# A change to a kernel

A Trainium2 kernel in raw Bass. Each change is traced through the code before it is run; then its result is given, and at the end why.

## The inputs

From the reference program:

~~~python
D_MODEL = 1024
BATCH = 1
SEQ = 256
DEPTH = 2
DEC_BATCH = 1
DEC_SEQ = 64
PAST_LEN = 512
CHUNK = 64
EPS = 1e-6
NEG_INF = -1e30
POOL_WINDOWS = (2, 4, 8, 16)
POOL_GROUPS = 4
POOL_GROUP_DIM = D_MODEL // 8
POOL_WIDTH = POOL_GROUPS * POOL_GROUP_DIM
POOL_HIST = 16 - 1
SWA_HEADS = 8
SWA_KV_HEADS = 2
SWA_HEAD_DIM = 64
SWA_GROUP = SWA_HEADS // SWA_KV_HEADS
SWA_WIDTH = SWA_HEADS * SWA_HEAD_DIM
SWA_KV_WIDTH = SWA_KV_HEADS * SWA_HEAD_DIM
WINDOW = 128
WINDOW_CHUNKS = WINDOW // CHUNK
BAND = WINDOW + CHUNK
NUM_BUCKETS = 32
MAX_DISTANCE = 128
MLA_HEADS = 8
MLA_NOPE_DIM = 64
MLA_ROPE_DIM = 32
MLA_QK_DIM = MLA_NOPE_DIM + MLA_ROPE_DIM
MLA_V_DIM = 64
MLA_Q_LORA = 384
MLA_KV_LORA = 256
MLA_WIDTH = MLA_HEADS * MLA_V_DIM
ROPE_THETA = 10000.0
Q_BLOCK = 128
N_BRANCH = 3
D_FF = -(-8 * D_MODEL // (3 * 256)) * 256
OFF_SWA_Q = POOL_WIDTH
OFF_SWA_K = OFF_SWA_Q + SWA_WIDTH
OFF_SWA_V = OFF_SWA_K + SWA_KV_WIDTH
OFF_MLA_Q = OFF_SWA_V + SWA_KV_WIDTH
~~~

The reference program's inputs, by name, type and shape:

~~~text
x_prompt: float32 [1, 256, 1024]
x_sample: float32 [1, 64, 1024]
cache_mla_latent: float32 [2, 1, 512, 256]
cache_mla_krope: float32 [2, 1, 512, 32]
cache_swa_k: float32 [2, 1, 128, 2, 64]
cache_swa_v: float32 [2, 1, 128, 2, 64]
state_pool: float32 [2, 1, 15, 512]
rel_bias: float32 [32, 8]
norm_mix: float32 [2, 1024]
w_in: float32 [2, 1024, 5024]
pool_w: float32 [2, 4, 128, 128]
pool_scale: float32 [2, 512]
swa_q_norm: float32 [2, 64]
swa_k_norm: float32 [2, 64]
swa_sink: float32 [2, 8]
mla_q_norm: float32 [2, 384]
mla_w_qup: float32 [2, 384, 768]
mla_kv_norm: float32 [2, 256]
mla_w_kvup: float32 [2, 256, 1024]
mla_qk_q_norm: float32 [2, 96]
mla_qk_k_norm: float32 [2, 96]
w_branch_pool: float32 [2, 512, 1024]
w_branch_swa: float32 [2, 512, 1024]
w_branch_mla: float32 [2, 512, 1024]
w_out: float32 [2, 1024, 1024]
norm_ffn: float32 [2, 1024]
w_gate_up: float32 [2, 1024, 5632]
w_down: float32 [2, 2816, 1024]
~~~

## The kernel

This version passes the check below. Parts that the changes do not touch are left out, as marked.

~~~python
import math
from contextlib import ExitStack
import concourse.bass as bass
import numpy as np
from concourse import mybir
F32 = mybir.dt.float32
F32R = mybir.dt.float32r
ALU = mybir.AluOpType
ACT = mybir.ActivationFunctionType
AX = mybir.AxisListType
ds = bass.ds
DEPTH, D, SEQ, DEC, PAST = 2, 1024, 256, 64, 512
T = SEQ + DEC
KC = D // 128
DFF = 2816
FC = DFF // 128
EPS = 1e-6
CHUNK, WINDOW, BAND = 64, 128, 192
MH, QK, NOPE, ROPE = 8, 96, 64, 32
NKEY = SEQ + DEC + PAST
KP = NKEY // 2
SK = (DEC + PAST) // 2
KB = -(-NKEY // 128)
POOLS = (2, 4, 8, 16)
HIST = 15
FULLW = HIST + SEQ + HIST + DEC
MSCALE = 1.0 / math.sqrt(QK)
U_KV, U_KR, U_QL, U_KVK, U_KVV, U_POOL, U_SK, U_SV, U_SQ, U_PW, U_QUP, U_GATE, U_MERGE, U_OUT, U_FFN, U_DOWN = (
    0, 2, 3, 6, 7, 8, 12, 13, 14, 18, 19, 22, 46, 58, 66, 110)
NU = 132
RING = 4
LEAD = 3
EARLY = 6
WARM = 5
T_KV, T_KR, T_QL, T_POOL, T_SK, T_SV, T_SQ, T_TV, T_PY, T_Q, T_ATT, T_MERGE, T_FFN = (
    0, 2, 3, 6, 10, 11, 12, 16, 18, 22, 30, 71, 87)
NT = 131
ITEMS, SW_ITEMS = 9, 5
BR_GATES = 12
def gate_unit(g):
    return U_GATE + (g if g < BR_GATES else BR_GATES + 3 * (g - BR_GATES))
def branch_unit(b, r):
    return U_GATE + BR_GATES + 3 * r + 1 + b
def gate_tile(g):
    if g < BR_GATES:
        return T_ATT + g + (0 if g < 2 else (g - 2) // 2)
    return T_ATT + BR_GATES + SW_ITEMS + 6 * (g - BR_GATES)
def branch_tile(b, m):
    return T_ATT + BR_GATES + SW_ITEMS + 6 * (m // 2) + 1 + 2 * b + m % 2
def item_tile(i):
    return T_ATT + (4 + 3 * i if i < SW_ITEMS else BR_GATES + SW_ITEMS + 6 * (i - SW_ITEMS) + 5)
N_KV, N_Q, N_SWK, NNORM = 0, 1, 2, 3
NSTAT = NNORM + 2
C_MIX, C_FFN, C_PS, C_SWQ, C_SWK, C_MQ, C_MKV, C_GQ, C_GK, C_SINK, NPAR = 0, 8, 16, 20, 21, 22, 25, 27, 28, 29, 33
K_ONES, K_BLK, K_ID, K_TAB, K_COR, K_EPS, K_ROW, K_NEG, NCST = 0, 128, 256, 384, 704, 768, 770, 898, 962
VBLK = [(0, 128), (64, 128), (256, 128), (128, 64), (192, 64), (384, 64)]
SWA = [(0, 64, 0, None), (0, 128, 0, None), (0, 192, 0, 3), (64, 192, 1, 4), (256, 192, 2, 5)]
class Signals:
    def __init__(self, sem):
        self.x_in = [sem(f"x_in{i}") for i in range(3)]
        self.warm_zero = sem("warm_zero")
        self.par_in = sem("par_in")
        self.cst_in = sem("cst_in")
# ... lines 64 to 81 left out
        self.tile_full = sem("tile_full")
        self.tile_free = sem("tile_free")
# ... lines 84 to 135 left out
        self.pt_copied_act = sem("pt_copied_act")
        self.yp_high = sem("yp_high")
        self.ya_high = sem("ya_high")
# ... lines 139 to 157 left out
def trunk(nc, w_all, x_in, par_in, cst_in, rb_in, oh_in, lat_in, kr_in, swk_in, swv_in, hist_in,
          y_out, lat_out, kr_out, k_out, v_out, pool_out, scratch):
    base = [(nc.sbuf_base + 63) // 64 * 64]
    def at(name, shape, dt, offset):
        return nc.alloc_sbuf_tensor_at(name, shape, dt, offset=offset)
    def size(shape):
        return int(np.prod(shape[1:])) * 4
    def sb(name, shape, dt=F32):
        t = at(name, shape, dt, base[0])
        base[0] += (size(shape) + 31) // 32 * 32
        return t
    X = sb("X", [128, KC, T])
    AH = sb("AH", [128, KC, T], F32R)
    AL = sb("AL", [128, KC, T], F32R)
    raw = sb("raw", [128, RING, 1024])
    WH = sb("WH", [128, RING, 1024], F32R)
    WL = sb("WL", [128, RING, 1024], F32R)
# ... lines 175 to 187 left out
    SQ = at("SQ", [128, 4, T], F32, r0)
# ... lines 189 to 191 left out
    Kt = sb("Kt", [98, MH, NKEY])
    V = sb("V", [128, 7, 512])
    rQ = base[0]
    Q = sb("Q", [98, MH, T])
    rz = base[0]
    qw = sb("qw", [128, 2, 5, 128])
    P2 = sb("P2", [64, 512])
    base[0] = rz + 10240
    Kn = at("Kn", [128, 2, MH, QK], F32, rz)
    sqn = at("sqn", [128, 2, 512], F32, rz + 2 * MH * QK * 4)
    Vs = sb("Vs", [128, 6, 128])
    kT = sb("kT", [128, 448])
    qsr = at("qsr", [128, 4, T], F32, rQ)
    kvr = at("kvr", [128, 2, T], F32, rQ)
    qlr = at("qlr", [128, 3, T], F32, rQ + 4 * T * 4)
    Pm = at("Pm", [128, 1408], F32, rz)
    PTm = at("PTm", [128, 1408], F32, rz + 1408 * 4)
    BH = at("BH", [128, KC, T], F32R, r1)
    BL = at("BL", [128, KC, T], F32R, r1 + KC * T * 4)
# ... lines 211 to 216 left out
    G = sb("G", [128, 16, T])
    yAH = sb("yAH", [128, 8, T], F32R)
    yAL = sb("yAL", [128, 8, T], F32R)
    Ps = sb("Ps", [128, 4, BAND])
    PTs = sb("PTs", [128, 512])
# ... lines 222 to 240 left out
    vT = at("vT", [128, 448], F32, o)
# ... lines 242 to 259 left out
    psum = nc.alloc_psum_tensor("psum", [128, 8, 512], F32)
    s = Signals(nc.alloc_semaphore)
    raw_ready = [nc.alloc_semaphore(f"raw_ready{i}") for i in range(RING)]
    DVE_STEPS, POOL_STEPS = 40, 10
    def tbank(t):
        return 4 + t % 4
    def kbank(kb):
        return 4 + 2 * (kb % 2)
    def key0(kb):
        return min(kb * 128, NKEY - 128)
    def col(c, l, rows=slice(0, 128), n=1):
        return par[rows, ds(l * NPAR + c, n)]
    ones = cst[:, K_ONES:K_ONES + 128]
    blk = cst[:, K_BLK:K_BLK + 128]
    ident = cst[:, K_ID:K_ID + 128]
# ... lines 275 to 278 left out
    MASKED = QK + 2
    NEG = -1e30
# ... lines 281 to 303 left out
            t = T_POOL + u - U_POOL
        elif u >= U_KVK:
            return (s.v_full if u == U_KVV else s.kn_full), l * KB + KB
        else:
            t = u
        return s.tile_full, l * NT + t + 1
    ctx = ExitStack()
    block = ctx.enter_context(nc.Block())
    @block.sync
    def _(sp):
        sp.dma_start(raw[:, 0, :], w_all[0]).then_inc(raw_ready[0], 16)
        sp.dma_start(par[:, 0:DEPTH * NPAR], par_in).then_inc(s.par_in, 16)
        sp.dma_start(rb[:], rb_in).then_inc(s.rb_in, 16)
# ... lines 317 to 321 left out
        for i in range(1, EARLY):
            for q in range(RING):
# ... lines 324 to 328 left out
                if n < 8:
                    if n == 0:
                        sp.wait_ge(s.brel_copied, 1)
                    sp.dma_start(scratch.rearrange("h (q r) -> h q r", r=257)[n:n + 1, :, 0:255],
                                 brel[n:n + 1, None, 0:255].to_broadcast([1, 64, 255])).then_inc(s.brel_out, 16)
                    continue
                n -= 8
# ... lines 336 to 338 left out
                src = scratch[n, 63:63 + 64 * 256].rearrange("(q r) -> q r", q=64)[:, 0:BAND]
                sp.dma_start(bias[t % 2 * 64:t % 2 * 64 + 64, 2 * kv + t // 2, :], src).then_inc(s.bias_in, 16)
        with sp.Fori(EARLY, DEPTH * NU // RING) as i:
            for q in range(RING):
# ... lines 343 to 356 left out
    def _(pe):
        mm = nc.tensor.matmul
        def products(out, slot, c0, cols, high, low, first, last):
            mm(out, WH[:, slot, c0:c0 + cols], high, start=first, stop=False)
            mm(out, WH[:, slot, c0:c0 + cols], low, start=False, stop=False)
            return mm(out, WL[:, slot, c0:c0 + cols], high, start=False, stop=last)
        def open_tile(l, t):
            if T_POOL <= t < T_POOL + 4:
                pe.wait_ge(s.v_ready if t % 2 else s.kn_ready, l * KB + KB - (1 if t < T_POOL + 2 else 0))
            elif t >= 4:
                pe.wait_ge(s.tile_free, l * NT + t - 3)
        def dense(l, u, t):
            open_tile(l, t)
            pe.wait_ge(s.split_ready, l * NU + u + 1)
            out = psum[:, tbank(t), 0:T]
            for k in range(KC):
                last = products(out, u % RING, k * 128, 128, AH[:, k, :], AL[:, k, :], k == 0, k == KC - 1)
            last.then_inc(s.tile_full, 1)
# ... lines 375 to 391 left out
        def stat_bank(l, idx):
            if idx >= 4:
                pe.wait_ge(s.std_ready, l * NSTAT + idx - 3)
            return idx % 4
        def stat_one(l, n, sem, value, mat, rows, sq, width):
            b = stat_bank(l, n + 1)
            pe.wait_ge(sem, value)
            mm(psum[0:rows, b, 0:width], mat, sq, start=True, stop=True).then_inc(s.stat_full, 1)
        def stat_mix(l, which):
            b = stat_bank(l, 0 if which == 0 else NSTAT - 1)
            pe.wait_ge(s.cst_in, 16)
            pe.wait_ge(s.brel_copied, 1)
            pe.wait_ge(s.sq_used, 16 * l + 8 * which + 8)
            mm(psum[:, b, 0:T], ones, ssum[:], start=True, stop=True).then_inc(s.stat_full, 1)
        def turn_rope(l):
            for kb in range(KB):
                last = nc.tensor.transpose(psum[:, 3, kb * ROPE:(kb + 1) * ROPE],
                                           krT[64:96, key0(kb):key0(kb) + 128], ident[64:96, 64:96])
            last.then_inc(s.kr_turned, 1)
# ... lines 411 to 452 left out
        def scores(l, i):
# ... lines 454 to 457 left out
                pe.wait_ge(s.stat_applied, l * NNORM + N_SWK + 1)
                pe.wait_ge(s.cache_k, 16 * l + 16)
            if i == SW_ITEMS:
                pe.wait_ge(s.tile_free, l * NT + T_Q + MH)
                pe.wait_ge(s.mask_rows, 7 * l + 7)
            if i < 5:
                k0, nk, _, _ = SWA[i]
                for tp in range(2):
                    for kv in range(2):
                        rows = slice(kv * 64, kv * 64 + 64)
                        last = mm(psum[:, kv, tp * BAND:tp * BAND + nk],
                                  qw[rows, tp, i, :],
                                  kT[rows, k0:k0 + nk], start=True, stop=True)
                last.then_inc(s.s_full, 1)
                return
            for j in range(2):
                for hq in range(2):
                    h = 2 * (i - 5) + hq
                    mm(psum[hq * 64:hq * 64 + 64, 2 + j, 0:SK], Q[0:QK, h, SEQ:T],
                       Kt[0:QK, h, SEQ + j * SK:SEQ + (j + 1) * SK], start=True, stop=True)
            for hq in range(2):
                h = 2 * (i - 5) + hq
                for b, c0, nk in ((0, 0, 128), (1, 128, 256)):
                    last = mm(psum[:, hq, c0:c0 + nk], Q[0:MASKED, h, b * 128:b * 128 + 128], Kt[0:MASKED, h, 0:nk],
                              start=True, stop=True)
            last.then_inc(s.s_full, 1)
        def turn(l, i):
            if i == 0:
                pe.wait_ge(s.mq_root, l + 1)
            pe.wait_ge(s.p_norm, l * ITEMS + i + 1)
            tr = nc.tensor.transpose
            if i < 5:
                second = SWA[i][3]
                for t in range(4):
                    last = tr(psum[:, 2, t * 128:t * 128 + 128], Ps[:, t, 0:128], ident)
                if second is not None:
                    for t in range(4):
                        last = tr(psum[0:64, 3, t * 128:t * 128 + 128], Ps[:, t, 128:192], ident)
            else:
                for hq in range(2):
                    for b in range(3):
                        tr(psum[:, hq, b * 128:b * 128 + 128], Pm[:, hq * 384 + b * 128:hq * 384 + b * 128 + 128], ident)
                for kk in range(4):
                    tr(psum[:, 2, kk * 128:kk * 128 + 128], Pm[:, 768 + kk * 128:896 + kk * 128], ident)
                last = tr(psum[:, 3, 0:128], Pm[:, 1280:1408], ident)
            last.then_inc(s.pt_full, 1)
        def values(l, i):
            t = item_tile(i)
            open_tile(l, t)
            pe.wait_ge(s.pt_copied, l * ITEMS + i + 1)
            b = tbank(t)
            if i == 0:
                pe.wait_ge(s.tile_free, l * NT + T_TV + 2)
            if i < 5:
                _, _, first, second = SWA[i]
                out = [psum[kv * 64:kv * 64 + 64, b, 0:256].rearrange("p (t q) -> p t q", t=4) for kv in range(2)]
                if second is not None:
                    pe.wait_ge(s.pt_copied_act, 7 * l + i - 1)
                for kv in range(2):
                    p1 = PTs[:, kv * 256:kv * 256 + 256].rearrange("k (t q) -> k t q", t=4)
                    last = mm(out[kv], Vs[:, first, kv * 64:kv * 64 + 64], p1, start=True, stop=second is None)
                if second is not None:
                    for kv in range(2):
                        p2 = P2[:, kv * 256:kv * 256 + 256].rearrange("k (t q) -> k t q", t=4)
                        last = mm(out[kv], Vs[0:64, second, kv * 64:kv * 64 + 64], p2, start=False, stop=True)
            else:
                pe.wait_ge(s.pt_copied_act, 7 * l + i - 1)
                if i == SW_ITEMS:
                    pe.wait_ge(s.pad_rows, l + 1)
                rows = [slice(0, 64), slice(64, 128)]
                cols = [slice((2 * (i - 5) + hq) * 64, (2 * (i - 5) + hq) * 64 + 64) for hq in range(2)]
# ... lines 529 to 540 left out
        def gate(l, g):
            dense(l, gate_unit(g), gate_tile(g))
        def branch(l, u, t, yh, yl, k0):
            pe.wait_ge(s.split_ready, l * NU + u + 1)
            for m2 in range(2):
                open_tile(l, t + m2)
                for k in range(4):
                    last = products(psum[:, tbank(t + m2), 0:T], u % RING, (4 * m2 + k) * 128, 128,
                                    yh[:, k0 + k, :], yl[:, k0 + k, :], k == 0, k == 3)
                last.then_inc(s.tile_full, 1)
        def ffn_pair(l, j, q0):
            for q in (q0, q0 + 1):
                t = T_FFN + q
                pe.wait_ge(s.tile_free, l * NT + j * 4 + (t - 3))
                pe.wait_ge(s.split_ready, l * NU + j * 4 + (U_FFN + q + 1))
                slot = (U_FFN + q) % RING
                for k in range(KC):
                    last = products(psum[:, tbank(t), 0:T], slot, k * 128, 128, AH[:, k, :], AL[:, k, :],
                                    k == 0, k == KC - 1)
                last.then_inc(s.tile_full, 1)
        pe.wait_ge(s.warm_zero, 1)
        for _ in range(WARM):
            mm(psum[:, tbank(3), 0:T], ssum[:, 0:128], ssum[:], start=True, stop=True)
        pe.wait_ge(s.rb_in, 32)
        mm(psum[0:8, 0, 0:256], rb[:], onehot[:], start=True, stop=True).then_inc(s.brel_mm, 1)
        for l in range(DEPTH):
            two_dense(l, U_KV, (tbank(T_KV), tbank(T_KV + 1)), AH, AL, s.h_ready, 16 * l, s.tile_full,
# ... lines 568 to 598 left out
                    last.then_inc(s.stat_full, 1)
            pe.wait_ge(s.tile_free, l * NT + T_SV + 1)
            pe.wait_ge(s.cache_v, 16 * l + 16)
            for half in range(2):
                t = T_TV + half
                open_tile(l, t)
                for e in range(4 * half, 4 * half + 4 - 2 * half):
                    c0, n = VBLK[e]
                    n = min(128, 448 - c0)
                    last = nc.tensor.transpose(psum[0:n, tbank(t), (e % 4) * 128:(e % 4) * 128 + 128],
                                               vT[:, c0:c0 + n], ident)
                last.then_inc(s.tile_full, 1)
            pe.wait_ge(s.std_ready, l * NSTAT + NSTAT - 1)
            for tp in range(2):
                pe.wait_ge(s.sq_swq, 4 * l + 2 * tp + 2)
                for i in range(SW_ITEMS):
                    c = 32 + 4 * i + tp
# ... lines 616 to 704 left out
    def _(act):
        A = nc.scalar.activation
        def high(l, u):
            act.wait_ge(raw_ready[u % RING], (l * (NU // RING) + u // RING + 1) * 16)
            if u >= RING:
                act.wait_ge(*used(l, u - RING))
            nc.scalar.copy(WH[:, u % RING, :], raw[:, u % RING, :]).then_inc(s.high_ready, 1)
        def norm_chunk(l, which, k, high=True, square=True):
            if high:
                act.wait_ge(s.x_ready, 16 * l + 8 * which + k + 1)
                A(AH[:, k, :], X[:, k, :], ACT.Copy, scale=col((C_MIX, C_FFN)[which] + k, l)).then_inc(s.h_high, 1)
            if square:
                if k >= 4:
                    act.wait_ge(s.sq_used, 16 * l + 8 * which + k - 3)
                A(SQ[:, k % 4, :], X[:, k, :], ACT.Square).then_inc(s.sq_ready, 1)
        def window_query(l, t):
            act.wait_ge(s.tile_free, l * NT + T_SQ + t + 1)
            A(sqw[:, t // 2, :, t % 2 * 64:t % 2 * 64 + 64], qsr[:, t, :].rearrange("p (c q) -> p c q", c=5), ACT.Square) \
                .then_inc(s.sq_swq, 1)
            A(qw[:, t // 2, :, t % 2 * 64:t % 2 * 64 + 64], qsr[:, t, :].rearrange("p (c q) -> p c q", c=5), ACT.Copy,
              scale=col(C_SWQ, l)).then_inc(s.qz_ready, 1)
        def root(l, n, rows, width, count, e=eps):
            idx = n + 1
            act.wait_ge(s.stat_full, l * NSTAT + idx + 1)
            if n == 0:
                act.wait_ge(s.rstd_ready, 2 * l + 1)
            if n >= 2:
                act.wait_ge(s.stat_applied, l * NNORM + n - 1)
            A(stdk[0:rows, n % 2, 0:width], psum[0:rows, idx % 4, 0:width], ACT.Sqrt, scale=1.0 / count,
              bias=e[0:rows]).then_inc(s.std_ready, 1)
        def rope_rows(l):
            act.wait_ge(s.kr_turned, l + 1)
            src = psum[:, 3, 0:KB * ROPE].rearrange("p (b d) -> p b d", b=KB)
            nc.scalar.copy(krn[:], src).then_inc(s.kr_rows, 1)
            A(krs[:], src, ACT.Square).then_inc(s.kr_square, 1)
        def key_square(l, kb):
            act.wait_ge(s.kn_full, l * KB + kb + 1)
            if kb >= 2:
                act.wait_ge(s.k_ssq, l * KB + kb - 1)
            A(sqn[:, kb % 2, :], psum[:, kbank(kb), :], ACT.Square).then_inc(s.k_square, 1)
        def value_copy(l, kb):
            n = 128 if kb < KB - 1 else 64
            act.wait_ge(s.v_full, l * KB + kb + 1)
            nc.scalar.copy(V[0:n, kb, :], psum[128 - n:128, kbank(kb) + 1, :]).then_inc(s.v_ready, 1)
        def key_root(l, kb):
            if kb == 0:
                act.wait_ge(s.kr_mean, l + 1)
            act.wait_ge(s.k_ssq, l * KB + kb + 1)
            A(rk[:, kb, :], ssq[:, kb, :], ACT.Sqrt, scale=1.0 / QK, bias=krm[:, 1, kb:kb + 1]).then_inc(s.k_std, 1)
        def key_columns(l, kb):
            c = 0 if kb < KB - 1 else 64
            if kb == 0:
                act.wait_ge(s.gains, l + 1)
            act.wait_ge(s.kt_full, 2 * (l * KB + kb) + 1)
            A(Kt[0:QK, 0:4, key0(kb) + c:key0(kb) + 128],
              psum[0:QK, 0, :].rearrange("p (h n) -> p h n", h=4)[:, :, c:128], ACT.Copy,
              scale=kgain[0:QK]).then_inc(s.kt_act, 1)
        def query_sine(l, h):
            act.wait_ge(s.q_turned, 8 * l + h + 1)
            nc.scalar.copy(Q[64:96, h, :], psum[96:128, tbank(T_Q + h), 0:T]).then_inc(s.q_plain, 1)
        def root_stream(l, which):
            idx = 0 if which == 0 else NSTAT - 1
            act.wait_ge(s.stat_full, l * NSTAT + idx + 1)
            A(stdk[:, 0, 0:T], psum[:, idx % 4, 0:T], ACT.Sqrt, scale=1.0 / D, bias=eps).then_inc(s.std_ready, 1)
        def gate_tanh(l, g):
            act.wait_ge(s.tile_free, l * NT + gate_tile(g) + 1)
            A(G[:, g, :], G[:, g, :], ACT.Tanh, scale=0.5).then_inc(s.gate_ready, 1)
        def softmax_exp(l, i):
            act.wait_ge(s.s_sub, l * ITEMS + i + 1)
            if i < 5:
                nk = SWA[i][1]
                A(small[:, 12:16], small[:, 8:12], ACT.Exp)
                for t in range(4):
                    ins = A(Ps[:, t, 0:nk], Ps[:, t, 0:nk], ACT.Exp, bias=small[:, 4 + t:5 + t],
                            accum_out=small[:, 16 + t:17 + t])
                ins.then_inc(s.p_ready, 1)
                return
            c = 5 * (i - SW_ITEMS)
# ... lines 783 to 786 left out
              bias=small[:, 28:29], accum_out=small[:, 12:13]).then_inc(s.p_ready, 1)
        def turned(l, i):
            if i < 2:
                return
            act.wait_ge(s.pt_full, l * ITEMS + i + 1)
            if i < SW_ITEMS:
                nc.scalar.copy(P2[:], psum[0:64, 3, :]).then_inc(s.pt_copied_act, 1)
                return
            nc.scalar.copy(PTm[:, 768:1280], psum[:, 2, :])
            nc.scalar.copy(PTm[:, 1280:1408], psum[:, 3, 0:128]).then_inc(s.pt_copied_act, 1)
        def branch_high(l, i):
            act.wait_ge(s.tile_full, l * NT + item_tile(i) + 1)
            if i < 5:
                out = yAH[:, 0:4, i * 64:i * 64 + 64]
                src = psum[:, tbank(item_tile(i)), 0:256].rearrange("p (t q) -> p t q", t=4)
            else:
                out, src = yAH[:, i - 1, :], psum[:, tbank(item_tile(i)), 0:T]
            nc.scalar.copy(out, src).then_inc(s.ya_high, 1)
        def ffn_high(l, j, f_off):
            act.wait_ge(s.fp_ready, l * FC + j * 2 + (f_off + 1))
            A(actH[:, ds(j * 2 + f_off, 1), :].rearrange("p a n -> p (a n)"), fp[:, f_off % 2, :], ACT.Copy,
              scale=0.5).then_inc(s.act_high, 1)
        def ffn_pair(l, j, p, first=False):
            for q in (2 * p, 2 * p + 1):
                if first and q == 0:
                    high(l, U_FFN + LEAD)
                    root_stream(l, 1)
                else:
                    u = U_FFN + q + LEAD
                    act.wait_ge(raw_ready[u % RING], (l * (NU // RING) + j + (u // RING + 1)) * 16)
                    act.wait_ge(s.tile_full, l * NT + j * 4 + (T_FFN + q))
                    nc.scalar.copy(WH[:, u % RING, :], raw[:, u % RING, :]).then_inc(s.high_ready, 1)
                if q == 2 * p:
                    if not (first and p == 0):
# ... lines 821 to 829 left out
        act.wait_ge(raw_ready[0], 16)
        nc.scalar.copy(WH[:, 0, :], raw[:, 0, :]).then_inc(s.high_ready, 1)
        act.wait_ge(s.par_in, 16)
        for k in range(4):
# ... lines 834 to 836 left out
        act.wait_ge(raw_ready[1], 16)
        nc.scalar.copy(WH[:, 1, :], raw[:, 1, :]).then_inc(s.high_ready, 1)
        act.wait_ge(s.x_in[2], 16)
        for k in range(2, 4):
            norm_chunk(0, 0, k, high=False)
        act.wait_ge(raw_ready[2], 16)
        nc.scalar.copy(WH[:, 2, :], raw[:, 2, :]).then_inc(s.high_ready, 1)
        for l in range(DEPTH):
            for k in range(4, KC):
# ... lines 846 to 855 left out
            if l > 0:
                act.wait_ge(s.out_k, 2 * 16 * l)
            act.dma_start(kT[:, 256:384], lay(swk_in).rearrange("a p n -> (a p) n")).then_inc(s.cache_k, 16)
            act.dma_start(vT[:, 256:384], lay(swv_in).rearrange("a p n -> (a p) n")).then_inc(s.cache_v, 16)
            root_stream(l, 0)
            high(l, 4)
# ... lines 862 to 1000 left out
    def _(dve):
        v = nc.vector
        TT, STT = v.tensor_tensor, v.scalar_tensor_tensor
        step = [0]
        def link(l, ins):
            ins.then_inc(s.dve_step, 1)
            step[0] += 1
            dve.wait_ge(s.dve_step, l * DVE_STEPS + step[0])
        def low(l, u):
            dve.wait_ge(s.high_ready, l * NU + u + 1)
            TT(WL[:, u % RING, :], raw[:, u % RING, :], WH[:, u % RING, :].bitcast(F32), ALU.subtract) \
                .then_inc(s.split_ready, 1)
        def full_tile(l, t):
            dve.wait_ge(s.tile_full, l * NT + t + 1)
            return psum[:, tbank(t), :]
        def scaled(l, t, out):
            p = full_tile(l, t)
            TT(out, p[:, 0:T], rstd[:], ALU.mult).then_inc(s.tile_free, 1)
        def norm_low(l, which, k):
            dve.wait_ge(s.h_high, 16 * l + 8 * which + k + 1)
            STT(AL[:, k, :], X[:, k, :], col((C_MIX, C_FFN)[which] + k, l), AH[:, k, :].bitcast(F32),
                ALU.mult, ALU.subtract).then_inc(s.h_ready, 1)
        def stream_rstd(l, which):
            dve.wait_ge(s.std_ready, l * NSTAT + (1 if which == 0 else NSTAT))
            v.reciprocal(rstd[:], stdk[:, 0, 0:T]).then_inc(s.rstd_ready, 1)
            dve.wait_ge(s.rstd_ready, 2 * l + which + 1)
        def recip(l, n, rows, width):
            dve.wait_ge(s.std_ready, l * NSTAT + n + 2)
            r = stdk[0:rows, n % 2, 0:width]
            link(l, v.reciprocal(r, r))
            return r
        def rope_mean(l):
            dve.wait_ge(s.kr_square, l + 1)
            v.tensor_reduce(krm[:, 0, :], krs[:], AX.X, ALU.add).then_inc(s.kr_sum, 1)
            dve.wait_ge(s.kr_sum, l + 1)
            v.tensor_scalar(krm[:, 1, :], krm[:, 0, :], 1.0 / QK, EPS, ALU.mult, ALU.add).then_inc(s.kr_mean, 1)
        def key_scale(l, kb):
            dve.wait_ge(s.k_square, l * KB + kb + 1)
            v.tensor_reduce(ssq[:, kb, :], sqn[:, kb % 2, :].rearrange("p (h d) -> p h d", h=MH), AX.X, ALU.add) \
                .then_inc(s.k_ssq, 1)
            dve.wait_ge(s.k_std, l * KB + kb + 1)
            v.reciprocal(rk[:, kb, :], rk[:, kb, :]).then_inc(s.k_recip, 1)
            dve.wait_ge(s.k_recip, l * KB + kb + 1)
            TT(Kn[:, kb % 2, :, 0:NOPE], psum[:, kbank(kb), :].rearrange("p (h d) -> p h d", h=MH),
               rk[:, kb, :, None].to_broadcast([128, MH, NOPE]), ALU.mult).then_inc(s.kn_ready, 1)
        def key_columns(l, kb):
            c = 0 if kb < KB - 1 else 64
            if kb == 0:
                dve.wait_ge(s.gains, l + 1)
            dve.wait_ge(s.kt_full, 2 * (l * KB + kb) + 2)
            v.tensor_scalar(Kt[0:QK, 4:8, key0(kb) + c:key0(kb) + 128],
                            psum[0:QK, 1, :].rearrange("p (h n) -> p h n", h=4)[:, :, c:128],
                            kgain[0:QK], None, ALU.mult).then_inc(s.kt_dve, 1)
        def merged_low(l, m):
            dve.wait_ge(s.m_high, 8 * l + m + 1)
            STT(BL[:, m, :], msum[:, m % 2, :], 0.5, BH[:, m, :].bitcast(F32), ALU.mult, ALU.subtract) \
                .then_inc(s.m_ready, 1)
        def branch_low(l, i):
            t = item_tile(i)
            dve.wait_ge(s.ya_high, l * ITEMS + i + 1)
            if i < 5:
                yh, yl = yAH[:, 0:4, i * 64:i * 64 + 64], yAL[:, 0:4, i * 64:i * 64 + 64]
                src = psum[:, tbank(t), 0:256].rearrange("p (t q) -> p t q", t=4)
            else:
                yh, yl, src = yAH[:, i - 1, :], yAL[:, i - 1, :], psum[:, tbank(t), 0:T]
            TT(yl, src, yh.bitcast(F32), ALU.subtract).then_inc(s.tile_free, 1)
        def gate_out(l, g):
            p = full_tile(l, gate_tile(g))
            TT(G[:, g, :], p[:, 0:T], rstd[:], ALU.mult).then_inc(s.tile_free, 1)
        def softmax_start(l, i):
            dve.wait_ge(s.s_full, l * ITEMS + i + 1)
            if i < 5:
                nk = SWA[i][1]
                sink = sink2[:]
                P = Ps[:, :, 0:nk]
# ... lines 1076 to 1081 left out
                v.tensor_scalar(small[:, 4:8], small[:, 24:28], -1.0, None, ALU.mult)
                TT(small[:, 8:12], sink, small[:, 24:28], ALU.subtract).then_inc(s.s_sub, 1)
                return
            if i == SW_ITEMS:
# ... lines 1086 to 1091 left out
        def softmax_end(l, i):
            dve.wait_ge(s.p_ready, l * ITEMS + i + 1)
            if i < 5:
                nk = SWA[i][1]
                P = Ps[:, :, 0:nk]
# ... lines 1097 to 1099 left out
                link(l, v.reciprocal(small[:, 20:24], small[:, 20:24]))
                TT(P, P, small[:, 20:24, None].to_broadcast([128, 4, nk]), ALU.mult).then_inc(s.p_norm, 1)
                return
            link(l, v.reciprocal(small[:, 16:21], small[:, 8:13]))
            for k, (p0, n) in enumerate(((0, 128), (384, 128), (128, 256), (512, 256), (768, 576))):
                ins = v.tensor_scalar(Pm[:, p0:p0 + n], Pm[:, p0:p0 + n], small[:, 16 + k:17 + k], None, ALU.mult)
            ins.then_inc(s.p_norm, 1)
        def mask_rows(l, n):
            rows = slice(QK, MASKED)
# ... lines 1109 to 1119 left out
            else:
                ins = v.memset(Q[rows, :, 64:256].rearrange("p h (a c) -> p h a c", a=3)[:, :, 0:3:2, :], 0.0)
            ins.then_inc(s.mask_rows, 1)
        def turned(l, i):
            dve.wait_ge(s.pt_full, l * ITEMS + i + 1)
            if i < 5:
                ins = v.tensor_copy(PTs[:], psum[:, 2, :])
            else:
                ins = v.tensor_copy(PTm[:, 0:768].rearrange("p (a n) -> p a n", a=2), psum[:, 0:2, 0:384])
            ins.then_inc(s.pt_copied, 1)
        def branch_out(l, b, m):
            p = full_tile(l, branch_tile(b, m))
            dve.wait_ge(s.gate_ready, 24 * l + 8 * b + m + 1)
            G_ = G[:, 8 * b + m, :]
            STT(G_, G_, 1.0, p[:, 0:T], ALU.add, ALU.mult).then_inc(s.tile_free, 1)
        def query_sum(l, h):
            dve.wait_ge(s.q_plain, 8 * l + h + 1)
            TT(Q[64:96, h, :], psum[64:96, tbank(T_Q + h), 0:T], Q[64:96, h, :], ALU.add).then_inc(s.tile_free, 1)
        def ffn_product(l, j, f_off):
            p = f_off % 2
            dve.wait_ge(s.ab_ready, l * FC + j * 2 + (f_off + 1))
            dve.wait_ge(s.th_ready, l * FC + j * 2 + (f_off + 1))
            STT(fp[:, p, :], fth[:, p, :], 1.0, fab[:, p, :], ALU.add, ALU.mult).then_inc(s.fp_ready, 1)
        def ffn_low(l, j, f_off):
            dve.wait_ge(s.fp_ready, l * FC + j * 2 + (f_off + 1))
            dve.wait_ge(s.act_high, l * FC + j * 2 + (f_off + 1))
            STT(actL[:, ds(j * 2 + f_off, 1), :].rearrange("p a n -> p (a n)"), fp[:, f_off % 2, :], 0.5,
                actH[:, ds(j * 2 + f_off, 1), :].rearrange("p a n -> p (a n)").bitcast(F32),
                ALU.mult, ALU.subtract).then_inc(s.act_ready, 1)
        def ffn_pair(l, j, p, first=False):
# ... lines 1150 to 1163 left out
        def first_low(u):
            dve.wait_ge(s.high_ready, u + 1)
            TT(WL[:, u, :], raw[:, u, :], WH[:, u, :].bitcast(F32), ALU.subtract).then_inc(s.split_ready, 1)
# ... lines 1167 to 1176 left out
        for l in range(DEPTH):
# ... lines 1178 to 1201 left out
            dve.wait_ge(s.ckv_high, l + 1)
            TT(ckvL[:, :, 0:T], ckv[:, :, 0:T], ckvH[:, :, 0:T].bitcast(F32), ALU.subtract).then_inc(s.ckv_ready, 1)
            scaled(l, T_QL + 1, qlr[:, 1, :])
            scaled(l, T_QL + 2, qlr[:, 2, :])
# ... lines 1206 to 1210 left out
            for q in range(10):
# ... lines 1212 to 1218 left out
                elif q < 6:
                    out = kT if q == 4 else vT
                    p = full_tile(l, T_POOL + q)
                    TT(out[:, 0:SEQ], p[:, 0:SEQ], rstd[:, 0:SEQ], ALU.mult)
                    TT(out[:, 384:448], p[:, SEQ:T], rstd[:, SEQ:T], ALU.mult).then_inc(s.tile_free, 1)
                else:
                    scaled(l, T_POOL + q, qsr[:, q - 6, :])
                if q == 0:
                    key_columns(l, KB - 1)
                    r = recip(l, N_Q, 128, T)
                    for c in range(3):
                        ins = STT(qlr[:, c, :], qlr[:, c, :], col(C_MQ + c, l), r, ALU.mult, ALU.mult)
                    ins.then_inc(s.stat_applied, 1)
                    dve.wait_ge(s.split_ready, l * NU + U_POOL + LEAD + 1)
                if q < 8:
                    low(l, U_POOL + q + 1 + LEAD)
                if 3 <= q < 7:
# ... lines 1236 to 1240 left out
                    for a, b, n in ((HIST, 0, SEQ), (2 * HIST + SEQ, SEQ, DEC)):
                        ins = STT(tR[:, g % 3, b:b + n], ws[:, a:a + n], 1.0 / POOLS[g], full[:, g, a:a + n],
                                  ALU.mult, ALU.subtract)
                    ins.then_inc(s.d_ready, 1)
                if 1 <= q < 5:
                    mask_rows(l, q - 1)
                if q == 5:
                    v.memset(V[64:128, 6, :], 0.0).then_inc(s.pad_rows, 1)
                if q == 1:
                    dve.wait_ge(s.cq_high, l + 1)
                    TT(cqL[:], qlr[:], cqH[:].bitcast(F32), ALU.subtract).then_inc(s.cq_ready, 3)
                if 5 <= q < 9:
                    g = q - 5
                    dve.wait_ge(s.d_high, 4 * l + g + 1)
                    TT(dL[:, g, :], tR[:, g % 3, :], dH[:, g, :].bitcast(F32), ALU.subtract).then_inc(s.d_low, 1)
            for half in range(2):
                p = full_tile(l, T_TV + half)
                if half == 0:
                    v.tensor_copy(Vs[:, 0:3, :], p[:, 0:384].rearrange("p (e c) -> p e c", e=3))
                    v.tensor_copy(Vs[0:64, 3, :], p[0:64, 384:512]).then_inc(s.tile_free, 1)
                else:
                    v.tensor_copy(Vs[0:64, 4:6, :], p[0:64, 0:256].rearrange("p (e c) -> p e c", e=2)) \
                        .then_inc(s.tile_free, 1)
            dve.wait_ge(s.swq_root, l + 1)
            link(l, v.reciprocal(rw[:], rw[:]))
            for g in range(4):
                dve.wait_ge(s.yp_high, 4 * l + g + 1)
                STT(yPL[:, g, :], psum[:, tbank(T_PY + g), 0:T], col(C_PS + g, l), yPH[:, g, :].bitcast(F32),
                    ALU.mult, ALU.subtract).then_inc(s.tile_free, 1)
            r = recip(l, N_SWK, 128, T)
            STT(kT[:, 0:SEQ], kT[:, 0:SEQ], col(C_SWK, l), r[:, 0:SEQ], ALU.mult, ALU.mult)
# ... lines 1272 to 1277 left out
            for h in range(MH):
                p = full_tile(l, T_Q + h)
                TT(p[64:128, 0:T], p[64:128, 0:T], tab[64:128], ALU.mult).then_inc(s.q_turned, 1)
                if h > 0:
                    query_sum(l, h - 1)
# ... lines 1283 to 1357 left out
        def link(l, ins):
            ins.then_inc(s.pool_step, 1)
            step[0] += 1
            pool.wait_ge(s.pool_step, l * POOL_STEPS + step[0])
        def sum_squares(l, which, k0=1, k1=KC):
            c = 16 * l + 8 * which
            for k in range(k0, k1):
                pool.wait_ge(s.sq_ready, c + k + 1)
                if k == 1:
                    g_.tensor_tensor(ssum[:], SQ[:, 0, :], SQ[:, 1, :], ALU.add).then_inc(s.sq_used, 2)
                else:
                    pool.wait_ge(s.sq_used, c + k)
                    g_.tensor_tensor(ssum[:], ssum[:], SQ[:, k % 4, :], ALU.add).then_inc(s.sq_used, 1)
        def low(l, u):
            pool.wait_ge(s.high_ready, l * NU + u + 1)
            g_.tensor_tensor(WL[:, u % RING, :], raw[:, u % RING, :], WH[:, u % RING, :].bitcast(F32), ALU.subtract) \
                .then_inc(s.split_ready, 1)
        def ab(l, j, p):
            pool.wait_ge(s.tile_free, l * NT + j * 4 + (T_FFN + 2 * p + 2))
            g_.tensor_tensor(fab[:, p, :], fa[:, p, :], fb[:, p, :], ALU.mult).then_inc(s.ab_ready, 1)
# ... lines 1378 to 1438 left out
def kernel(x_prompt, x_sample, cache_mla_latent, cache_mla_krope, cache_swa_k, cache_swa_v,
# ... lines 1440 to 1445 left out
    def tiles(w):
        k, m = w.shape
        return w.reshape(k // 128, 128, m // 128, 128).transpose(2, 0, 1, 3)
    def units(ts):
        n = -(-len(ts) // 8)
        out = np.zeros((8 * n, 128, 128), np.float32)
        out[:len(ts)] = ts
        return out.reshape(n, 8, 128, 128).transpose(0, 2, 1, 3).reshape(n, 128, 1024)
    def by_m(w):
        return units(tiles(w).reshape(-1, 128, 128))
# ... lines 1456 to 1487 left out
    def cols(g):
        return a32(g).reshape(-1, 128).T
    par = np.zeros((128, DEPTH, NPAR), np.float32)
    for l in range(DEPTH):
# ... lines 1492 to 1494 left out
        par[:, l, C_SWQ] = np.tile(a32(swa_q_norm[l]), 2)
        par[:, l, C_SWK] = np.tile(a32(swa_k_norm[l]), 2)
# ... lines 1497 to 1543 left out
    args = [nc.dram_tensor(k, a.shape, F32, kind="ExternalInput").ap() for k, a in arrays.items()]
    args += [nc.dram_tensor(k, shape, F32, kind="ExternalOutput").ap() for k, shape in outs.items()]
    args.append(nc.dram_tensor("scratch", (8, 64 * 257), F32, kind="Internal").ap())
# ... lines 1547 to 1558 left out
~~~

## The check

Each version is built for the chip and then run in the instruction-level simulator with its race detector on. The run must end, and the outputs must be finite and agree with the reference within bounds. A version can fail by a data race, a semaphore race, a deadlock, NaN or inf, wrong values, a read of memory that it has not written, or a refusal by the build. The simulator fills memory that was never written with NaN and refuses most reads of bytes that still belong to an earlier tile.

## Change 1, to the kernel above

~~~diff
--- before.py
+++ after.py
@@ -53,8 +53,8 @@
 NSTAT = NNORM + 2
 C_MIX, C_FFN, C_PS, C_SWQ, C_SWK, C_MQ, C_MKV, C_GQ, C_GK, C_SINK, NPAR = 0, 8, 16, 20, 21, 22, 25, 27, 28, 29, 33
 K_ONES, K_BLK, K_ID, K_TAB, K_COR, K_EPS, K_ROW, K_NEG, NCST = 0, 128, 256, 384, 704, 768, 770, 898, 962
-VBLK = [(0, 128), (64, 128), (256, 128), (128, 64), (192, 64), (384, 64)]
-SWA = [(0, 64, 0, None), (0, 128, 0, None), (0, 192, 0, 3), (64, 192, 1, 4), (256, 192, 2, 5)]
+VBLK = (0, 64, 128, 256, 320)
+SWA = [(0, 64, 0, 0, None), (0, 128, 0, 0, None), (0, 192, 0, 1, 0), (64, 192, 1, 2, 1), (256, 192, 3, 4, 2)]
 class Signals:
     def __init__(self, sem):
         self.x_in = [sem(f"x_in{i}") for i in range(3)]
@@ -195,11 +195,12 @@
     Q = sb("Q", [98, MH, T])
     rz = base[0]
     qw = sb("qw", [128, 2, 5, 128])
-    P2 = sb("P2", [64, 512])
+    P2 = sb("P2", [128, 256])
+    V2 = sb("V2", [128, 3, 128])
     base[0] = rz + 10240
     Kn = at("Kn", [128, 2, MH, QK], F32, rz)
     sqn = at("sqn", [128, 2, 512], F32, rz + 2 * MH * QK * 4)
-    Vs = sb("Vs", [128, 6, 128])
+    Vs = sb("Vs", [128, 5, 128])
     kT = sb("kT", [128, 448])
     qsr = at("qsr", [128, 4, T], F32, rQ)
     kvr = at("kvr", [128, 2, T], F32, rQ)
@@ -307,6 +308,10 @@
         else:
             t = u
         return s.tile_full, l * NT + t + 1
+    def window_out(i, tp):
+        b = tbank(item_tile(i))
+        out = psum[:, b, tp * 128:tp * 128 + 128] if SWA[i][4] is None else psum[:, (3, b)[tp], 0:128]
+        return out.rearrange("p (h q) -> p h q", h=2)
     ctx = ExitStack()
     block = ctx.enter_context(nc.Block())
     @block.sync
@@ -461,25 +466,36 @@
                 pe.wait_ge(s.tile_free, l * NT + T_Q + MH)
                 pe.wait_ge(s.mask_rows, 7 * l + 7)
             if i < 5:
-                k0, nk, _, _ = SWA[i]
+                k0, nk, _, _, _ = SWA[i]
                 for tp in range(2):
-                    for kv in range(2):
-                        rows = slice(kv * 64, kv * 64 + 64)
-                        last = mm(psum[:, kv, tp * BAND:tp * BAND + nk],
-                                  qw[rows, tp, i, :],
-                                  kT[rows, k0:k0 + nk], start=True, stop=True)
+                    for h in range(2):
+                        for kv in range(2):
+                            rows, half = slice(kv * 64, kv * 64 + 64), slice(h * 64, h * 64 + 64)
+                            last = mm(psum[half, kv, tp * BAND:tp * BAND + nk], qw[rows, tp, i, half],
+                                      kT[rows, k0:k0 + nk], start=True, stop=True)
                 last.then_inc(s.s_full, 1)
                 return
-            for j in range(2):
+            def sample():
+                for j in range(2):
+                    for hq in range(2):
+                        h = 2 * (i - 5) + hq
+                        last = mm(psum[hq * 64:hq * 64 + 64, 2 + j, 0:SK], Q[0:QK, h, SEQ:T],
+                                  Kt[0:QK, h, SEQ + j * SK:SEQ + (j + 1) * SK], start=True, stop=True)
+                return last
+            def prompt():
                 for hq in range(2):
                     h = 2 * (i - 5) + hq
-                    mm(psum[hq * 64:hq * 64 + 64, 2 + j, 0:SK], Q[0:QK, h, SEQ:T],
-                       Kt[0:QK, h, SEQ + j * SK:SEQ + (j + 1) * SK], start=True, stop=True)
-            for hq in range(2):
-                h = 2 * (i - 5) + hq
-                for b, c0, nk in ((0, 0, 128), (1, 128, 256)):
-                    last = mm(psum[:, hq, c0:c0 + nk], Q[0:MASKED, h, b * 128:b * 128 + 128], Kt[0:MASKED, h, 0:nk],
-                              start=True, stop=True)
+                    for b, c0, nk in ((0, 0, 128), (1, 128, 256)):
+                        last = mm(psum[:, hq, c0:c0 + nk], Q[0:MASKED, h, b * 128:b * 128 + 128],
+                                  Kt[0:MASKED, h, 0:nk], start=True, stop=True)
+                return last
+            if i == SW_ITEMS:
+                prompt()
+                pe.wait_ge(s.tile_free, l * NT + item_tile(SW_ITEMS - 1) + 1)
+                last = sample()
+            else:
+                sample()
+                last = prompt()
             last.then_inc(s.s_full, 1)
         def turn(l, i):
             if i == 0:
@@ -487,12 +503,15 @@
             pe.wait_ge(s.p_norm, l * ITEMS + i + 1)
             tr = nc.tensor.transpose
             if i < 5:
-                second = SWA[i][3]
+                second = SWA[i][4]
                 for t in range(4):
-                    last = tr(psum[:, 2, t * 128:t * 128 + 128], Ps[:, t, 0:128], ident)
+                    k0 = 64 if second is not None and t % 2 else 0
+                    last = tr(psum[:, 2, t * 128:t * 128 + 128], Ps[:, t, k0:k0 + 128], ident)
                 if second is not None:
-                    for t in range(4):
-                        last = tr(psum[0:64, 3, t * 128:t * 128 + 128], Ps[:, t, 128:192], ident)
+                    flat = Ps[:].rearrange("p t k -> p (t k)")
+                    for kv in range(2):
+                        c = 2 * kv * BAND + 128
+                        last = tr(psum[:, 3, kv * 128:kv * 128 + 128], flat[:, c:c + 128], ident)
             else:
                 for hq in range(2):
                     for b in range(3):
@@ -509,17 +528,24 @@
             if i == 0:
                 pe.wait_ge(s.tile_free, l * NT + T_TV + 2)
             if i < 5:
-                _, _, first, second = SWA[i]
-                out = [psum[kv * 64:kv * 64 + 64, b, 0:256].rearrange("p (t q) -> p t q", t=4) for kv in range(2)]
-                if second is not None:
+                first, second = SWA[i][2:4], SWA[i][4]
+                dims = [slice(kv * 64, kv * 64 + 64) for kv in range(2)]
+                if second is None:
+                    for kv in range(2):
+                        last = mm(psum[dims[kv], b, 0:256], Vs[:, first[0], dims[kv]], PTs[:, kv * 256:kv * 256 + 256],
+                                  start=True, stop=True)
+                else:
                     pe.wait_ge(s.pt_copied_act, 7 * l + i - 1)
-                for kv in range(2):
-                    p1 = PTs[:, kv * 256:kv * 256 + 256].rearrange("k (t q) -> k t q", t=4)
-                    last = mm(out[kv], Vs[:, first, kv * 64:kv * 64 + 64], p1, start=True, stop=second is None)
-                if second is not None:
-                    for kv in range(2):
-                        p2 = P2[:, kv * 256:kv * 256 + 256].rearrange("k (t q) -> k t q", t=4)
-                        last = mm(out[kv], Vs[0:64, second, kv * 64:kv * 64 + 64], p2, start=False, stop=True)
+                    for tp in range(2):
+                        rows = slice(tp * 64, tp * 64 + 64)
+                        for kv in range(2):
+                            mm(psum[dims[kv], (3, b)[tp], 0:128], V2[rows, second, dims[kv]],
+                               P2[rows, kv * 128:kv * 128 + 128], start=True, stop=False)
+                    for tp in range(2):
+                        for kv in range(2):
+                            c = (2 * kv + tp) * 128
+                            last = mm(psum[dims[kv], (3, b)[tp], 0:128], Vs[:, first[tp], dims[kv]],
+                                      PTs[:, c:c + 128], start=False, stop=True)
             else:
                 pe.wait_ge(s.pt_copied_act, 7 * l + i - 1)
                 if i == SW_ITEMS:
@@ -602,11 +628,8 @@
             for half in range(2):
                 t = T_TV + half
                 open_tile(l, t)
-                for e in range(4 * half, 4 * half + 4 - 2 * half):
-                    c0, n = VBLK[e]
-                    n = min(128, 448 - c0)
-                    last = nc.tensor.transpose(psum[0:n, tbank(t), (e % 4) * 128:(e % 4) * 128 + 128],
-                                               vT[:, c0:c0 + n], ident)
+                for e, c0 in enumerate((VBLK[0:3], VBLK[3:5])[half]):
+                    last = nc.tensor.transpose(psum[:, tbank(t), e * 128:e * 128 + 128], vT[:, c0:c0 + 128], ident)
                 last.then_inc(s.tile_full, 1)
             pe.wait_ge(s.std_ready, l * NSTAT + NSTAT - 1)
             for tp in range(2):
@@ -790,18 +813,18 @@
                 return
             act.wait_ge(s.pt_full, l * ITEMS + i + 1)
             if i < SW_ITEMS:
-                nc.scalar.copy(P2[:], psum[0:64, 3, :]).then_inc(s.pt_copied_act, 1)
+                nc.scalar.copy(P2[:], psum[:, 3, 0:256]).then_inc(s.pt_copied_act, 1)
                 return
             nc.scalar.copy(PTm[:, 768:1280], psum[:, 2, :])
             nc.scalar.copy(PTm[:, 1280:1408], psum[:, 3, 0:128]).then_inc(s.pt_copied_act, 1)
         def branch_high(l, i):
             act.wait_ge(s.tile_full, l * NT + item_tile(i) + 1)
             if i < 5:
-                out = yAH[:, 0:4, i * 64:i * 64 + 64]
-                src = psum[:, tbank(item_tile(i)), 0:256].rearrange("p (t q) -> p t q", t=4)
-            else:
-                out, src = yAH[:, i - 1, :], psum[:, tbank(item_tile(i)), 0:T]
-            nc.scalar.copy(out, src).then_inc(s.ya_high, 1)
+                for tp in range(2):
+                    ins = nc.scalar.copy(yAH[:, 2 * tp:2 * tp + 2, i * 64:i * 64 + 64], window_out(i, tp))
+                ins.then_inc(s.ya_high, 1)
+                return
+            nc.scalar.copy(yAH[:, i - 1, :], psum[:, tbank(item_tile(i)), 0:T]).then_inc(s.ya_high, 1)
         def ffn_high(l, j, f_off):
             act.wait_ge(s.fp_ready, l * FC + j * 2 + (f_off + 1))
             A(actH[:, ds(j * 2 + f_off, 1), :].rearrange("p a n -> p (a n)"), fp[:, f_off % 2, :], ACT.Copy,
@@ -1059,11 +1082,12 @@
             t = item_tile(i)
             dve.wait_ge(s.ya_high, l * ITEMS + i + 1)
             if i < 5:
-                yh, yl = yAH[:, 0:4, i * 64:i * 64 + 64], yAL[:, 0:4, i * 64:i * 64 + 64]
-                src = psum[:, tbank(t), 0:256].rearrange("p (t q) -> p t q", t=4)
+                for tp in range(2):
+                    yh, yl = (y[:, 2 * tp:2 * tp + 2, i * 64:i * 64 + 64] for y in (yAH, yAL))
+                    ins = TT(yl, window_out(i, tp), yh.bitcast(F32), ALU.subtract)
             else:
-                yh, yl, src = yAH[:, i - 1, :], yAL[:, i - 1, :], psum[:, tbank(t), 0:T]
-            TT(yl, src, yh.bitcast(F32), ALU.subtract).then_inc(s.tile_free, 1)
+                ins = TT(yAL[:, i - 1, :], psum[:, tbank(t), 0:T], yAH[:, i - 1, :].bitcast(F32), ALU.subtract)
+            ins.then_inc(s.tile_free, 1)
         def gate_out(l, g):
             p = full_tile(l, gate_tile(g))
             TT(G[:, g, :], p[:, 0:T], rstd[:], ALU.mult).then_inc(s.tile_free, 1)
@@ -1257,10 +1281,13 @@
                 p = full_tile(l, T_TV + half)
                 if half == 0:
                     v.tensor_copy(Vs[:, 0:3, :], p[:, 0:384].rearrange("p (e c) -> p e c", e=3))
-                    v.tensor_copy(Vs[0:64, 3, :], p[0:64, 384:512]).then_inc(s.tile_free, 1)
+                    v.tensor_copy(V2[0:64, 0:2, :], p[64:128, 128:384].rearrange("p (e c) -> p e c", e=2))
+                    v.tensor_copy(V2[64:128, 0:2, :], p[0:64, 0:256].rearrange("p (e c) -> p e c", e=2)) \
+                        .then_inc(s.tile_free, 1)
                 else:
-                    v.tensor_copy(Vs[0:64, 4:6, :], p[0:64, 0:256].rearrange("p (e c) -> p e c", e=2)) \
-                        .then_inc(s.tile_free, 1)
+                    v.tensor_copy(Vs[:, 3:5, :], p[:, 0:256].rearrange("p (e c) -> p e c", e=2))
+                    v.tensor_copy(V2[0:64, 2, :], p[64:128, 128:256])
+                    v.tensor_copy(V2[64:128, 2, :], p[0:64, 0:128]).then_inc(s.tile_free, 1)
             dve.wait_ge(s.swq_root, l + 1)
             link(l, v.reciprocal(rw[:], rw[:]))
             for g in range(4):
~~~

### Trace

1. Hunks in diff order.
 - `VBLK` becomes five key starts; `SWA` rows gain a pair of first-block indices and a `V2` index.
 - `P2` becomes [128,256]; `V2` [128,3,128] is new; `Vs` shrinks from 6 to 5 blocks.
 - `window_out(i, tp)` is a new view: bank b, or (3, b)[tp].
 - `scores`: each window matmul is split into two 64-query halves. Item 5 issues the prompt part, a new `tile_free` wait, then the sample part.
 - `turn`: shifted 128-key cut for odd t, and two flat transposes into bank 3.
 - `values`: `V2`×`P2` goes first, then `Vs`×`PTs`; outputs are in banks 3 and b.
 - T_TV transposes: three blocks, then two.
 - ACT `turned`: a new shape; ACT `branch_high`, DVE `branch_low`: new shapes, two instructions per window item.
 - DVE T_TV evacuation: fills `Vs` and `V2`.

2. Space. `qw` takes 2·5·128·4 = 5120 bytes, so `P2` is rz+5120..6144 and `V2` rz+6144..7680, below the reset `base[0] = rz + 10240`. `Vs` is rz+10240..12800. The old `Vs` ended at 13312, so the total falls by 512. `PTm` spans rz+5632..11264, which covers half of `P2`, all of `V2` and `Vs[:, 0:2]`; `kT` stays clear. Total space closes here.

3. Can `V2` meet the live data it aliases? `sqn` starts at rz+6144. Its reader is DVE `key_scale`, which waits on `k_square` from the ACT writer; DVE writes `V2` after the whole q loop, in which the last `key_columns` already ran. For `PTm`, DVE writes it after `pt_full` of item 5, and ACT likewise. Both `PTs` and old `P2` were already single buffers overwritten after `pt_full` of the next item, so the passing schedule must have `values(i)` ahead of `turn(i+1)` on PE. The Trainium skill states that matmuls complete in program order, so `pt_full(5)` covers the `V2` reads of item 4.
 `Pm` reaches rz+5632 and so covers 128 columns of `P2`, as before, but now partitions 64–127 hold data too. Any order that protected partitions 0–63 from the item 5 softmax covers the last value matmuls: the `P2` reads now precede the `Vs` ones in the same call.

4. Block contents. `VBLK` gives keys 0–127, 64–191, 128–255, 256–383, 320–447.
 - Half 0: `p[64:128,128:384]` gives `V2[0:64,0]` = keys 128–191 and `V2[0:64,1]` = 192–255. `p[0:64,0:256]` gives `V2[64:128,0]` = 0–63 and `V2[64:128,1]` = 64–127.
 - Half 1: `V2[0:64,2]` = 384–447, `V2[64:128,2]` = 256–319. `Vs[:,3:5]` holds the last two blocks.
 All of `vT` 0–447 is written: 0–255 and 384–447 by DVE, 256–383 by the cache DMA, and PE waits for `T_SV + 1` and `cache_v`. The copies move partitions 64–127 to 0–63 and back, with one PSUM input at a quadrant start and fp32 throughout. ACT's `psum[128 - n:128]` to `V[0:n]` is the same kind of shift, but on another engine; the Trainium skill states no bar to it on VectorE, and its quadrant hang needs two SBUF tensor inputs, which these copies lack.

5. Item 2 by hand (k0=0, `(0, 1)`, 0). Ps index t = 2kv+tp, partition h·64+q. For t=0, keys 0–127 go to bank 2; for t=1, keys 64–191. Flat start for kv=0 is 128: 64 columns are t=0 keys 128–191, the next 64 are t=1 keys 0–63. For kv=1 it is 512, t=2 key 128. So `P2[0:64]` pairs with `V2[0:64,0]` (128–191) and `P2[64:128]` with `V2[64:128,0]` (0–63). `Vs[:,0]` meets t even, `Vs[:,1]` t odd. Each set sums to keys 0–191 once. Item 3: blocks 1, 2 are 64–191 and 128–255; `V2` index 1 is 192–255 and 64–127. Item 4: 256–383, 320–447, with 384–447 and 256–319. All agree.
 Items 0 and 1: `PTs[:, kv*256...]` is columns (tp,h,q), written to 0:256 of bank b, and `window_out` reads tp·128. Item 0 still multiplies 128 keys of which 64 are live; that padding lies in unseen lines, unaltered.

6. PE accumulation and bank rules. In `values`, tp=0 uses rows 0–63 into bank 3, tp=1 rows 64–127 into bank b: different row tiles write different banks, as the Trainium skill's PSUM page requires. The later K=128 matmul uses all rows, including those of the earlier tile, so the two cannot run side by side on disjoint rows. Groups: `start=True` clears one bank over two quadrants (kv·64..+63), and tp, kv give four disjoint bank × quadrant pairs. Starting four before finishing any is therefore safe. In `scores`, kv picks both the row tile and the bank, and each write is start and stop. Halves h land at partitions 0 or 64, the old layout. Legal.

7. Is bank 3 free when `values` writes it? It holds the transposes read by ACT. `pe.wait_ge(s.pt_copied_act, 7 * l + i - 1)` at i=2 asks 7l+1, the first ACT copy of the layer, and comes before the first bank 3 write. Closed. ACT then reads bank 3 and b after `tile_full`; DVE reads after `ya_high`, on the second ACT copy. ScalarE and VectorE queues are FIFO, so the one increment stands for both.

8. Can `turn(3)` overwrite bank 3 before `branch_low(2)` has read it? `turn(3)` waits only for `p_norm`, at l·9+4, issued by DVE `softmax_end(3)`. Gate tiles between (offsets 11 and 12) wait for offsets 7 and 8 to be freed, not 10, so `open_tile` does not cover it. The order rests on `branch_low(2)` preceding `softmax_end(3)` on DVE's FIFO queue, and the loop that calls them is left out. Tile order puts `branch_low(2)` (offset 10) before `gate_out` of 11 and 12, which fits but does not prove it. This stays the open risk of a race.

9. Could the new wait in `scores(5)` stall for ever? It asks `tile_free` of l·NT + T_ATT+17, met by `branch_low(4)`, which needs `values(4)`. If PE issued `scores(5)` before `values(4)`, a deadlock would follow. Old `scores(5)` wrote banks 2 and 3, which DVE and ACT copy after `turn(4)`; the waits for those copies that are printed stand in `values(4)`, so `scores(5)` most naturally follows it. DVE must also run `branch_low(4)` before `softmax_start(5)`; its call order is left out. The sample part is what touches bank 3, so the wait stands at the right place, and item 5's prompt part touches only banks 0 and 1. Items 6 to 8 need no such wait, since bank 3 no longer carries a value output.

10. Remaining places. `P2` refill for item 3 by ACT waits `pt_full(3)`, behind `values(2)` on PE. Operand shapes: `yAH[:, 2tp:2tp+2, i*64...]` is [128,2,64], the same as `window_out`; the TT has one PSUM and one SBUF input. `stop=False` groups all close with `stop=True`. No unpacking of a five-field row is left with four names in the printed lines.

11. Weighing. The arithmetic, layout and PSUM groups agree at every item. The riskiest access is the bank 3 value output. ACT's earlier copy is closed by `pt_copied_act`, and the item 5 sample matmuls by the new `tile_free` wait; reuse by `turn(3)` and `turn(4)` rests on unseen DVE order through `p_norm`. A race there, or a cycle through the new wait, ranks next. The forecast is a pass.

Verdict before the run: it passes the check (chance of passing: 75 in 100).

### Result

The version passed the check. It also gave the right result on a Trainium2 chip.

## Why change 1 passed

A near version failed with a data race:

~~~text
PsumBankConflict: PSUM bank conflict (core 0): Activation READ(psum) and the earlier PE WRITE(psum) both use PSUM bank 3, partitions 0-31, and nothing orders them: the earlier instruction is PE instruction #1078 and engine Activation is only synchronized with PE instructions through #1075.
Prior Instruction I-1526 :  PE Matmult out=[dt.float32@psum_set+1536:[[4096, 64], [1, 288]]] in=[dt.float32@Kt_70_set+544:[[6656, 96], [1, 288]], dt.float32@Q_72_set+256:[[2560, 96], [1, 64]]] start_tensor_calc=True stop_tensor_calc=True tile_size=(128, 64) tile_position=(0, 0) 
[cut]
~~~

From that version to this one:

~~~diff
--- before.py
+++ after.py
@@ -476,14 +476,25 @@
                 last.then_inc(s.s_full, 1)
                 return
-            for j in range(2):
+            def sample():
+                for j in range(2):
+                    for hq in range(2):
+                        h = 2 * (i - 5) + hq
+                        last = mm(psum[hq * 64:hq * 64 + 64, 2 + j, 0:SK], Q[0:QK, h, SEQ:T],
+                                  Kt[0:QK, h, SEQ + j * SK:SEQ + (j + 1) * SK], start=True, stop=True)
+                return last
+            def prompt():
                 for hq in range(2):
                     h = 2 * (i - 5) + hq
-                    mm(psum[hq * 64:hq * 64 + 64, 2 + j, 0:SK], Q[0:QK, h, SEQ:T],
-                       Kt[0:QK, h, SEQ + j * SK:SEQ + (j + 1) * SK], start=True, stop=True)
-            for hq in range(2):
-                h = 2 * (i - 5) + hq
-                for b, c0, nk in ((0, 0, 128), (1, 128, 256)):
-                    last = mm(psum[:, hq, c0:c0 + nk], Q[0:MASKED, h, b * 128:b * 128 + 128], Kt[0:MASKED, h, 0:nk],
-                              start=True, stop=True)
+                    for b, c0, nk in ((0, 0, 128), (1, 128, 256)):
+                        last = mm(psum[:, hq, c0:c0 + nk], Q[0:MASKED, h, b * 128:b * 128 + 128],
+                                  Kt[0:MASKED, h, 0:nk], start=True, stop=True)
+                return last
+            if i == SW_ITEMS:
+                prompt()
+                pe.wait_ge(s.tile_free, l * NT + item_tile(SW_ITEMS - 1) + 1)
+                last = sample()
+            else:
+                sample()
+                last = prompt()
             last.then_inc(s.s_full, 1)
         def turn(l, i):
~~~

The weak place is bank 3 between items 4 and 5. For items 2 to 4 `window_out(i, 0)` puts half of the value output in bank 3, and ACT `branch_high` and DVE `branch_low` read it there. The sample matmuls of `scores(l, 5)` write the same bank through `psum[hq * 64:hq * 64 + 64, 2 + j, 0:SK]` at j=1. The added line `pe.wait_ge(s.tile_free, l * NT + item_tile(SW_ITEMS - 1) + 1)` holds them until `branch_low(4)` has finished. That function first waits for `ya_high` on ACT's second copy, so both readers are done. The prompt part may run early because it touches banks 0 and 1 only.

The near version lacks this wait. Its message names a PE write at offset 1536 (3·512, bank 3), with `Q` at 256 (h=0) and `Kt` at 544 (256 + 288): j=1, hq=0 of item 5. ACT was ordered only through PE #1075. Two j=0 matmuls fit between that and #1078, so #1075 is likely the last matmul of `values(4)` and the read likely `branch_high(4)`; the message does not name the read. The deciding rule, that two engines may not be unordered on one bank and quadrant, is in the message and in the Trainium skill's PSUM page. The chip run was also right.

The trace in hindsight. The forecast was right. Step 9 decided it: the sample part touches bank 3, the prompt part does not, and the new wait stands between them. Steps 3, 8 and 9 rested on left-out call orders: `values(i)` ahead of `turn(i+1)` on PE, `branch_low(2)` ahead of `softmax_end(3)` on DVE, and `values(4)` ahead of `scores(5)`. The pass shows that the run ends and that the race detector finds no conflict at `turn(3)`, so those doubts are settled for the simulator. The near message's #1075 and #1078 fit `values(4)` directly ahead of `scores(5)`.

To carry over. When a change places an output in a PSUM bank that had been only scratch, list every later writer of that bank and check that each waits for the last reader on every engine, not just for the older scratch copy.
